# A change to a kernel

A Trainium2 kernel in raw Bass. Each change is traced through the code before it is run; then its result is given, and at the end why.

## The inputs

From the reference program:

~~~python
D_MODEL = 1024
BATCH = 1
SEQ = 256
DEPTH = 1
HEAD_DIM = 64
BLOCK = 128
N_META = 16
META_PAD = BLOCK - N_META
WINDOW = 128
ROPE_THETA = 10000.0
RMS_EPS = 1e-6
NEG_INF = -1e30
SWA_Q_HEADS = 16
SWA_KV_HEADS = 4
SWA_GROUP = SWA_Q_HEADS // SWA_KV_HEADS
SWA_WIDTH = SWA_Q_HEADS * HEAD_DIM
DIFF_HEADS = 8
DIFF_V_DIM = 2 * HEAD_DIM
DIFF_WIDTH = DIFF_HEADS * DIFF_V_DIM
D_FF = ((8 * D_MODEL // 3 + 255) // 256) * 256
QA_COLS = SWA_Q_HEADS * HEAD_DIM
KA_COLS = SWA_KV_HEADS * HEAD_DIM
VA_COLS = SWA_KV_HEADS * HEAD_DIM
QB_COLS = DIFF_HEADS * 2 * HEAD_DIM
KB_COLS = DIFF_HEADS * 2 * HEAD_DIM
VB_COLS = DIFF_WIDTH
GATE_COLS = 2 * D_MODEL
IN_COLS = QA_COLS + KA_COLS + VA_COLS + QB_COLS + KB_COLS + VB_COLS + GATE_COLS
DN_HEADS = 4
DN_DK = 128
DN_DV = 128
CONV_K = 4
CHUNK = 64
DSA_HEADS = 8
DSA_DH = 64
Q_RANK = 256
KV_RANK = 128
IDX_HEADS = 8
IDX_DIM = 64
TOPK_MAX = 256
Q_BLOCK = 128
NUM_BUCKETS = 32
MAX_DISTANCE = 128
MEM_LEN = 256
X_HEADS = 4
def setup_inputs(seed=0):
    out = dict(first_inputs(seed))
    for name, value in second_inputs(seed + 1).items():
        if name != "x":
            out[name + "_2"] = value
    return out
def setup_inputs(seed=0):
    import zlib
    import numpy as np
    out = dict(_drawn_inputs(seed))
    spreads = {}
    factors = {'attn_sink': 8.0,
     'lambda_k2': 5.773,
     'post_ffn_gain': 3.562,
     'g_mix_2': 3.544,
     'dn_norm_g_2': 8.0,
     'q_norm_g_2': 5.053,
     'kv_norm_g_2': 8.0,
     'kidx_ln_g_2': 5.594,
     'kidx_ln_b_2': 8.0,
     'g_xattn_2': 8.0,
     'g_mem_2': 8.0,
     'g_ffn_2': 6.349,
     'g_final_2': 2.798}
    for name, (base, spread) in spreads.items():
        noise = np.random.default_rng([zlib.crc32(name.encode()), seed]).standard_normal(out[name].shape)
        drawn = base * np.exp(spread * noise) if base else spread * noise
        out[name] = __import__('jax').numpy.asarray(drawn.astype(out[name].dtype))
    for name, factor in factors.items():
        out[name] = (out[name] * factor).astype(out[name].dtype)
    return out
~~~

## The kernel

This version passes the check below. Parts that the changes do not touch are left out, as marked.

~~~python
from contextlib import ExitStack
import numpy as np
import concourse.bass as bass
from concourse import mybir
F32 = mybir.dt.float32
F32R = mybir.dt.float32r
ALU = mybir.AluOpType
ACT = mybir.ActivationFunctionType
AX = mybir.AxisListType.X
MUL, ADD, SUB, MAX = ALU.mult, ALU.add, ALU.subtract, ALU.max
NEG = -1e30
NR, NM = 256, 16
# ... lines 13 to 92 left out
    def wait_ge(self, signal, *key):
        n = (signal.at.get(key[0], 1) if self.counting else signal.at[key[0]]) if key else signal.n
        if self.seen.get(signal, 0) < n:
            self.e.wait_ge(signal.sem, n)
            self.seen[signal] = n
# ... lines 98 to 120 left out
            live.append([gens.pop(0)[1], 0])
            at = 0
        at += 1
        for g in list(live):
            if g[1] % pace == 0 and next(g[0], None) is None:
                live.remove(g)
            g[1] += 1
        yield 1
STAGES = {"swa": ((0, 1, "s"), (0, 1, "s0"), (1, 0, "s1"), (1, 0, "x0"), (2, 0, "x1"), (3, 0, "n"), (4, 1, "p0"), (4, 1, "p1"),
                  (5, 1, "v"), (6, 0, "t")),
          "diff": ((0, 1, "s"), (0, 1, "s0"), (1, 0, "s1"), (1, 0, "x0"), (2, 0, "x1"), (3, -1, "c"), (4, 1, "p"), (5, 1, "v"),
                   (7, -1, "n"), (8, 1, "t"))}
HEADS = [("swa", h) for h in range(8)] + [("diff", h) for h in range(8)]
STARTS = [6, 9, 12, 15, 18, 22, 26, 30, 34, 37, 40, 43, 46, 49, 52, 55]
CROSS = [(k, 1, ("cross", h, part)) for k, h, part in (
    (3, 0, "s"), (3, 0, "x"), (4, 1, "s"), (4, 1, "x"), (4, 0, "t"), (5, 0, "o"), (5, 1, "t"), (6, 2, "s"), (6, 2, "x"),
    (6, 1, "o"), (7, 2, "t"), (8, 3, "s"), (8, 3, "x"), (8, 2, "o"), (9, 3, "t"), (10, 3, "o"))]
MIXING = (
    (),
    (),
    (),
    (),
    (('delta', 'gates0', 0), ('dsa', 'pre0', 0)),
    (),
    (('delta', 'gates1', 0), ('dsa', 'pre0b', 0), ('delta', 'gates2', 0), ('kvout',), ('dsa', 'pre0c', 0)),
    (('dsa', 'vr', 0),),
    (),
    (('delta', 'cums0', 0), ('dsa', 'pre1', 0)),
    (('delta', 'cums1', 0), ('taps', 4), ('dsa', 'pre2', 0)),
    (('delta', 'decay0', 0), ('delta', 'decay1', 0), ('taps', 6), ('dsa', 'index', 0), ('taps', 5)),
    (('convs', 4), ('convs', 5), ('taps', 7), ('taps', 8)),
    (('taps', 9), ('convs', 6)),
    (('convs', 7), ('dsa', 'pre3', 0)),
    (('dsa', 'index', 1), ('dsa', 'index', 2), ('delta', 'ssq', 1), ('taps', 10), ('taps', 11), ('dsa', 'index', 3),
     ('delta', 'kk', 0), ('delta', 'scale', 0), ('delta', 'inv', 0), ('convs', 8)),
# ... lines 156 to 164 stand in the diff
     ('convs', 3), ('delta', 'lev_c', 3), ('dsah', 0, 1), ('convs', 2), ('delta', 'lev_b', 4), ('delta', 'lev_a', 5),
     ('dsah', 0, 2), ('delta', 'lev_c', 4), ('dsah', 0, 6), ('delta', 'v', 0), ('dsah', 0, 3), ('dsah', 0, 5),
     ('delta', 'kq', 0), ('dsah', 0, 4), ('delta', 'lev_b', 5), ('dsah', 1, 6), ('dsah', 1, 2), ('dsah', 2, 0),
     ('dsah', 3, 0), ('delta', 'ssq', 0), ('dsah', 1, 3), ('dsah', 2, 1), ('delta', 'uw', 0), ('dsah', 3, 1), ('dsah', 2, 5),
     ('dsah', 2, 2), ('dsah', 1, 4), ('dsah', 4, 0), ('dsah', 5, 0), ('dsah', 2, 6), ('delta', 'chunk', 0), ('dsah', 3, 2),
     ('dsah', 1, 5), ('dsah', 2, 3), ('dsah', 3, 6), ('delta', 'chunk', 1), ('dsah', 4, 2), ('delta', 'o1', 0),
     ('dsah', 4, 1), ('delta', 'chunk', 2), ('dsah', 3, 3), ('dsah', 2, 4), ('delta', 'rn_a', 0), ('dsah', 4, 6),
     ('delta', 'chunk', 3), ('dsah', 5, 1), ('delta', 'rn_z', 0), ('dsah', 3, 4), ('delta', 'o1', 1), ('dsah', 4, 3),
     ('delta', 'rn_a', 1), ('dsah', 5, 2), ('dsah', 6, 0), ('dsah', 4, 4), ('dsah', 5, 6), ('delta', 'rn_z', 1),
     ('dsah', 3, 5), ('dsah', 6, 1), ('delta', 'rn_b', 0), ('dsah', 5, 3), ('dsah', 6, 6), ('dsah', 6, 2),
     ('delta', 'rn_b', 1), ('dsah', 6, 5), ('dsah', 4, 5), ('dsah', 7, 1), ('dsah', 5, 4), ('dsah', 6, 3)),
    (('dsah', 7, 6), ('dsah', 7, 2)),
    (('dsah', 5, 5), ('dsah', 6, 4), ('dsah', 7, 0), ('dsah', 7, 3)),
    (('dsah', 7, 4),),
    (('dsah', 7, 5),),
)
MIX = [(k - 1, 1, token) for k, tokens in enumerate(MIXING) for token in tokens]
def alike(order, i):
    a, b = [("feat", n) if form == "feat" else ("rows", {"featk": 4, "tok": 2, "rows": 4}[form] * n)
            for _, form, _, n in (order[i], order[i - HL])]
    return a == b
def schedule():
    plan, order, halves, done, behind_split = [], [], [], set(), []
    state = {"rope": 0}
    def step(*token):
        plan.append(token)
    def ahead(n=2 * HL, taken=0):
        step("ahead", len(halves) + n, len(halves) + taken)
    def take(i, j, taken=1):
        ahead(taken=taken)
        while behind_split:
            step(*behind_split.pop(0))
        halves.append((i, j))
    def unit(token, name, form, at, n=256):
        order.append((name, form, at, n))
# ... lines 200 to 424 left out
def program(nc, A, out):
    with ExitStack() as ctx:
# ... lines 427 to 475 left out
        delta_pe, delta_pc, delta_act, delta_dve, delta_pool = [signal("delta_" + n) for n in ("pe", "pc", "act", "dve", "pool")]
# ... lines 477 to 481 left out
        pools = {"all": banks, "gemm": banks[0:3], "head": banks[3:8], "big": banks[0:2], "small": banks[2:8],
                 "four": banks[4:8]}
        pools.update((f"bank{i}", [b]) for i, b in enumerate(banks))
        held = {}
        def ps(*key):
            return held[key]
# ... lines 488 to 572 left out
        NORM = {
            "n1": (X, xs0, R1, par_of("pre_mix"), "small"), "nm": (memt, xsm, R3b, par_of("g_mem"), "all"),
# ... lines 575 to 615 left out
        CF = F[:, 3108:6180]
# ... lines 617 to 619 left out
        U = slot(CF[:, 1024:2048])
        KD = slot(SC[:, 2048:3072])
        WTf = [SC[:, 1024 + 512 * c:1536 + 512 * c] for c in range(2)]
        WT = [m.rearrange("p (k n) -> p k n", k=8) for m in WTf]
        S, S2 = S1[:, 0], S1[:, 0].rearrange("p h n -> p (h n)")
        DTf, Xif, LTf, T1f, XTf = SC[:, 0:512], SC[:, 3072:3584], F[:, 9388:9900], SA[:, 1536:2048], F[:, 512:1024]
        DT, Xi, LT, T1, XT = [m.rearrange("p (k n) -> p k n", k=8) for m in (DTf, Xif, LTf, T1f, XTf)]
        CHUNKS = (slice(0, 64), slice(64, 128))
        be, gg, tmp, tmp2, tmp3, ex = [stat("dn" + n, 8) for n in ("be", "gg", "t1", "t2", "t3", "ex")]
        gc, last = stat("gc", 32), stat("last", 16)
# ... lines 630 to 666 left out
        def tensor(e, counting):
            p = Lane(e, counting)
            def claim(pool, key, *freed):
                b = next_bank(pools[pool])
                for signal_, k in b.freed:
                    p.wait_ge(signal_, k)
                b.freed = freed
                held[key] = b.t
                return b.t
# ... lines 676 to 681 left out
            def feat(o, i, j, R, n, ready, *keys):
                hi, lo = unit(i)
                c = slice(j * 128, j * 128 + 128)
# ... lines 685 to 691 left out
            def featk(B, i, part, R, ready, key):
                hi, lo = unit(i)
                p.wait_ge(lo_split, (i, part))
                for kt in range(4 * part, 4 * part + 4):
                    p.wait_ge(*ready(kt))
                    for j in range(2):
                        o, c = B[:, 256 * j:256 * j + 256], slice(j * 128, j * 128 + 128)
# ... lines 699 to 702 left out
            def wide(B, i, j, R, ready):
                hi, lo = unit(i)
                c = slice(j * 128, j * 128 + 128)
# ... lines 706 to 710 left out
            def fed(kind, f, j, part, i):
                ready = normed("nf1" if f == "f1" else "nf2")
                if j not in WIDE:
                    return pair(kind, (f, j), part, i, "four", R1, ready, (ffn_dve, (kind, f, j)))
                B = claim("four", (kind, f, j, part), (ffn_dve, (kind, f, j, part)))
                p.wait_ge(lo_split, (i, part))
                wide(B, i, part, R1, ready).then_inc(gemm(("half", i, part), ("unit", i), (kind, f, j, part)))
            def tok(B, i, t, ks, R, ready):
                hi, lo = unit(i)
                at, n, c = order[i][2][0], order[i][3], slice(128 * t, 128 * t + 128)
# ... lines 721 to 756 left out
            def first():
                B = claim("small", ("n1", "sq"), (norm_dve, ("n1", "ms", 2)))
# ... lines 759 to 761 left out
            def turnm():
                B = claim("small", ("n1", "TX"), (norm_dve, ("n1", "xv")))
                p.wait_ge(norm_dve, ("n1", "sc", 2))
                tr(B[:, 0:128], metas).then_inc(norm_pe(("n1", "TX")))
            def turnx(s, u):
                B = claim("four", (s, "T", 2 * u), (norm_dve, (s, "lo", 2 * u + 1)))
# ... lines 768 to 773 left out
            def rsb_(s):
                B = claim("four", (s, "rsb"), (norm_dve, (s, "rsb")))
                p.wait_ge(norm_pool, (s, "rs"))
                for i in range(2):
                    m = mm(B[:, 128 * i:128 * i + 128], row_scale(s)[:, i:i + 1].to_broadcast([128, 128]), ident)
# ... lines 779 to 785 left out
            def ropek(part, i):
# ... lines 787 to 791 left out
                for kt in range(4 * part, 4 * part + 4):
                    p.wait_ge(norm_dve, ("n1", "lo", kt))
                    for k in range(2):
                        o, c = ps("rope", k)[:, 0:256], slice(k * 128, k * 128 + 128)
# ... lines 796 to 809 left out
            def scores(x, t, Q, K, done):
                for c in range(2):
                    u, r = 2 * t + c, slice(64 * c, 64 * c + 64)
# ... lines 813 to 916 left out
            def mem(vals, u, part, i):
                if vals:
                    two("mem", (1, u), part, i, "four", R3b, normed("nm"), lambda t: (mem_act, (1, u, t)))
                else:
                    pair("mem", (0, u), part, i, "four", R3b, normed("nm"), (mem_act, (0, u)))
# ... lines 922 to 925 left out
            def down(f, j, part, i):
# ... lines 927 to 932 left out
                for t in (part,) if end else range(2):
                    for hf in range(2):
                        if j == 0 and part == 0:
                            claim(f"bank{2 * t + hf}", ("down", f, t, hf),
                                  (post_dve, ("p2", "v")) if f == "f1" else (fin_dve, ("x", t, hf)))
                        B = ps("down", f, t, hf)
                        c, d = slice(128 * t, 128 * t + 128), slice(512 * hf, 512 * hf + 512)
# ... lines 940 to 943 left out
                        if (t, hf) == (1, 1):
                            m.then_inc(gemm(("half", i, 0 if end else part), ("half", i, part), ("unit", i), ("down", f, j),
                                            ("down", f, 1, 1)))
                        elif end:
                            m.then_inc(gemm(("down", f, t, hf)))
# ... lines 949 to 956 left out
            def four(t, o, f):
                for h in range(4):
                    m = f(o[:, 128 * h:128 * h + 128], t, h)
                return m
            def mm(o, a, b):
                return e.matmul(o, a, b, start=True, stop=True)
            def turned64(o, i, r):
                return mm(o, i, cbf("one64")[r, :])
            def blocks(key, B, f):
# ... lines 966 to 968 left out
                second.then_inc(delta_pe(key))
            def delta(name, k):
                if name == "cums0":
                    B = claim("small", ("cums",), (delta_dve, "gc"))
                    p.wait_ge(delta_dve, "gg")
                    p.wait_ge(cb_in, 0)
                    mm(B[:, 0:8], cbf("tri"), gg)
                    mm(B[:, 8:16], cbf("same"), gg)
                    mm(B[:, 16:24], cbf("sel0"), gg)
                    mm(B[:, 24:32], cbf("sel1"), gg).then_inc(delta_pe("cums"))
                if name == "decay0":
                    B = claim("small", ("decay",), (delta_dve, "dect"))
                    blocks("decay", B, lambda o, r, q: mm(o, gg[r, q:q + 1].to_broadcast([64, 64]), cbf("low")[r, :]))
                if name == "ssq":
                    B = claim("small", ("ssq", k), (delta_dve, ("ssq", k)))
                    p.wait_ge(set_dve, "one")
                    for h in range(4):
                        p.wait_ge(conv_act, ("sq", 4 * k + h))
                        for t in range(2):
                            c = 64 * (4 * t + h)
                            m = mm(B[:, c:c + 64], XB[4 * k + h][:, 3 + 128 * t:131 + 128 * t], ones.to_broadcast([128, 64]))
                    m.then_inc(delta_pe(("ssq", k)))
                if name == "kn":
                    for t in range(2):
                        B = claim("small", ("kn", t), (delta_act, ("kd", t)))
                        four(t, B, lambda o, t, h: tr(o, KT[:, t, h, :])).then_inc(delta_pe(("kn", t)))
                if name == "v":
                    for b in range(8, 12):
                        p.wait_ge(conv_act, ("out", b))
                    for t in range(2):
                        B = claim("small", ("v", t), (delta_act, ("rv", t)))
                        four(t, B, lambda o, t, h: tr(o, CV[:, 8 + h, 128 * t:128 * t + 128])).then_inc(delta_pe(("v", t)))
                if name == "kk":
                    for b in range(4, 8):
                        p.wait_ge(conv_act, ("out", b))
                    B = claim("small", ("kk",), (delta_dve, "LT"))
                    blocks("kk", B, lambda o, r, q: mm(o, KT[:, q // 4, q % 4, r], KT[:, q // 4, q % 4, r]))
                if name == "kq":
                    for b in range(4):
                        p.wait_ge(conv_act, ("out", b))
                    B = claim("small", ("kq",), (delta_dve, "QK"))
                    blocks("kq", B, lambda o, r, q: mm(o, KT[:, q // 4, q % 4, r], QT[:, q // 4, q % 4, r]))
                if name == "xi0":
                    B = claim("small", ("xi0",), (delta_act, "xi0"))
                    p.wait_ge(delta_dve, ("xt", 0))
                    blocks("xi0", B, lambda o, r, q: turned64(o, XT[r, q, :], r))
                if name == "lev_a":
                    B = claim("small", ("t1", k), (delta_dve, ("t1", k)))
                    p.wait_ge(delta_dve, "LT")
                    p.wait_ge(*((delta_dve, ("xi", k - 1)) if k > 1 else (delta_act, "xi0")))
                    blocks(("t1", k), B, lambda o, r, q: mm(o, LT[r, q, :], Xi[r, q, :]))
                if name == "lev_b" and k < 5:
                    B = claim("small", ("xi", k), (delta_dve, ("xi", k)))
                    p.wait_ge(delta_dve, ("t1", k))
                    p.wait_ge(*((delta_act, ("xt", k - 1)) if k > 1 else (delta_dve, ("xt", 0))))
                    blocks(("xi", k), B, lambda o, r, q: mm(o, XT[r, q, :], T1[r, q, :]))
                if name == "lev_b" and k == 5:
                    B = claim("small", ("dxt", k), (delta_dve, ("xt", k)))
                    p.wait_ge(delta_dve, ("t1", k))
                    p.wait_ge(delta_act, ("xt", k - 1))
                    blocks(("xt", k), B, lambda o, r, q: mm(o, T1[r, q, :], XT[r, q, :]))
                if name == "lev_c":
                    B = claim("small", ("dxt", k), (delta_act, ("xt", k)))
                    p.wait_ge(delta_dve, ("xi", k))
                    blocks(("xt", k), B, lambda o, r, q: turned64(o, Xi[r, q, :], r))
                if name == "uw":
                    for t in range(2):
                        B = claim("small", ("U", t), (delta_act, ("U", t)))
                        p.wait_ge(delta_dve, ("xt", 5))
                        p.wait_ge(delta_act, ("rv", t))
                        for h in range(4):
                            first, second = [mm(B[r, 128 * h:128 * h + 128], XT[r, 4 * t + h, :], RV[r, t, h, :]) for r in CHUNKS]
                        first.then_inc(delta_pc(("U", t)))
                        second.then_inc(delta_pe(("U", t)))
                    banks_ = [claim("small", ("WT", c), (delta_dve, ("WT", c))) for c in range(2)]
                    p.wait_ge(delta_act, ("rk", 1))
                    for q in range(8):
                        first, second = [mm(banks_[c][:, 64 * q:64 * q + 64], RK[r, q // 4, q % 4, :], XT[r, q, :])
                                         for c, r in enumerate(CHUNKS)]
                    first.then_inc(delta_pc(("WT", 0)))
                    second.then_inc(delta_pe(("WT", 1)))
# ... lines 1050 to 1073 stand in the diff
                    second.then_inc(delta_pe(("o1", k)))
                if name == "rn_b":
                    B = claim("four", ("mix", k), (delta_dve, ("mix", k)))
                    p.wait_ge(delta_dve, ("z", k))
                    four(k, B, lambda o, t, h: tr(o, O1[:, t, h, :])).then_inc(delta_pe(("mix", k)))
            def dsa(name, k):
                if name == "vr":
                    B = claim("small", ("vr",), (dsa_dve, "vr"))
                    p.wait_ge(small_in, 0)
                    mm(B[0:8, 0:384], rb, onehot).then_inc(dsa_pe("vr"))
                if name == "pre1":
                    B = claim("small", ("cq",), (dsa_act, "cq"))
                    B2 = claim("small", ("ck",), (dsa_dve, "ck"))
                    p.wait_ge(dsa_dve, "tl")
                    for b in range(2):
                        for t in range(2):
                            m = tr(B[:, 256 * b + 128 * t:256 * b + 128 * t + 128], TL[:, t, 8 + 128 * b:136 + 128 * b])
                    m.then_inc(dsa_pe("cq"))
                    for t in range(2):
                        tr(B2[:, 128 * t:128 * t + 128], TL[:, t, 264:392])
                    for t in range(2):
                        m = tr(B2[0:64, 256 + 128 * t:384 + 128 * t], TL[:, t, 392:456])
                    m.then_inc(dsa_pe("ck"))
                if name == "pre2":
                    B = claim("small", ("cn",), (dsa_dve, "cn"))
                    p.wait_ge(dsa_dve, "ckT")
                    for t in range(2):
                        m = tr(B[:, 128 * t:128 * t + 128], ckT[:, 128 * t:128 * t + 128])
                    m.then_inc(dsa_pe("cn"))
                if name in ("pre2", "pre3"):
                    p.wait_ge(dsa_act, "cq")
                    for key, wsrc in (("qi", wqi),) if name == "pre2" else (("qu", wuq),):
                        for b in range(0, 4, 2):
                            B = claim("small", (key, b), (dsa_act, (key, b)))
                            for j in range(2):
# ... lines 1109 to 1112 left out
                if name == "index":
                    t, n = k // 2, TILES[k // 2][1]
                    for h in range(4 * (k % 2), 4 * (k % 2) + 4):
                        b0 = 64 * (h % 2)
                        B = claim("small", ("rel", t, h), (dsa_act, ("rel", t, h)))
                        p.wait_ge(dsa_act, ("qi", 2))
                        p.wait_ge(dsa_dve, "ck")
                        mm(B[:, 0:n], QI[b0:b0 + 64, h // 2, 128 * t:128 * t + 128], kiT[b0:b0 + 64, 0:n]).then_inc(
                            dsa_pe(("rel", t, h)))
            def dsah(h, part):
                if part == 0 and h % 2 == 0:
                    p.wait_ge(dsa_act, ("qu", 2))
                    pair_ = [claim("small", ("qab", i), (dsa_act, ("qab", i))) for i in (h, h + 1)]
                    for i, B in zip((h, h + 1), pair_):
                        r = slice(64 * (i % 2), 64 * (i % 2) + 64)
                        mm(B[:, 0:256], wuk[r, h // 2, :], QU[r, h // 2, :]).then_inc(dsa_pe(("qab", i)))
                if part == 1:
                    B = claim("small", ("ds", h), (dsa_dve, ("max", h)))
                    p.wait_ge(dsa_act, ("qab", h))
                    q = qab[h % 2]
                    mm(B[:, 0:128], q[:, 0:128], ckT[:, 0:128])
                    mm(B[:, 128:384], q[:, 128:256], ckT[:, :]).then_inc(dsa_pe(("ds", h)))
                if part == 3:
                    B = claim("small", ("dp", h), (dsa_dve, ("dpt", h)))
# ... lines 1137 to 1140 left out
                if part == 4:
                    B, pr = claim("small", ("ol", h), (dsa_act, ("ol", h))), prs[h % 2]
# ... lines 1143 to 1146 left out
                if part == 5 and h % 2:
                    B = claim("small", ("dm", h // 2), (dsa_dve, ("mix", h // 2)))
                    for i in (h - 1, h):
                        r0 = 64 * (i % 2)
                        p.wait_ge(dsa_act, ("ol", i))
                        mm(B[r0:r0 + 64, 0:256], wuv[:, i, :], OL[:, i % 4, :]).then_inc(dsa_pe(("dm", h // 2), ("wuv", i)))
            def xq(u, j, i):
                pair("xq", u, j, i, "big", R1, normed("nxa"), (query_act, u))
            def cross(h, part):
                if part == "s":
                    p.wait_ge(query_act, h)
                    p.wait_ge(kv_in, 0)
                    B = claim("four", ("xs", h), (cross_act, ("exp", h, 1)))
# ... lines 1160 to 1164 left out
                if part == "t":
                    B = claim("four", ("xt", h), (cross_dve, ("pt", h)))
# ... lines 1167 to 1172 left out
                if part == "o":
                    B = claim("four", ("xo", h), (cross_dve, ("ox", h)))
# ... lines 1175 to 1180 left out
            parts = {"first": first, "turn": turn, "turnx": turnx, "rsb": rsb_, "rope": rope, "ropek": ropek, "turnm": turnm, "v": v, "vt": vt, "swa": swa, "diff": diff, "gate": gate, "bsw": bsw, "bdf": bdf,
                     "out": out_, "mem": mem, "upg": upg, "upu": upu, "down": down, "tail": tail, "conv": conv, "zg": zg,
                     "delta": delta, "dsa": dsa, "dsah": dsah, "xq": xq, "cross": cross}
# ... lines 1184 to 1188 left out
        def vector(e, counting):
            d = Lane(e, counting)
            def stt(o, a, s, b, op0, op1):
                return e.scalar_tensor_tensor(out=o, in0=a, scalar=s, in1=b, op0=op0, op1=op1)
# ... lines 1193 to 1196 left out
            def split(i, k):
                d.wait_ge(hi_split, (i, k))
                e.tensor_tensor(half_of(wlo[i % HL], i, k), half_of(raw[i % RAW], i, k), f32(half_of(whi[i % HL], i, k)),
                                SUB).then_inc(lo_split(i, (i, k)))
            def rows(s):
# ... lines 1202 to 1210 left out
                for c in range(2):
                    cs = slice(512 * c, 512 * c + 512)
# ... lines 1213 to 1216 left out
            def first():
# ... lines 1218 to 1223 left out
                for c, i in ((0, 0), (0, 1), (1, 0)):
                    cs = slice(512 * c, 512 * c + 512)
# ... lines 1226 to 1229 left out
            def turnx(s, u):
                d.wait_ge(norm_act, (s, "hi", 2 * u + 1))
                for b in (2 * u, 2 * u + 1):
                    stt(R1[1][:, b, 0:256], ps(s, "T", 2 * u)[:, b % 2 * 256:b % 2 * 256 + 256], GAIN[s](b),
                        f32(R1[0][:, b, 0:256]), MUL, SUB).then_inc(norm_dve((s, "lo", b)))
# ... lines 1235 to 1251 left out
            def turn(s, pairs=(0, 2, 4, 6)):
                R, gain = NORM[s][2:4]
                for b in pairs:
                    for j in range(2):
                        d.wait_ge(norm_act, (s, "hi", b + 1))
                        stt(R[1][:, b + j, 0:256], ps(s, "T", b)[:, j * 256:(j + 1) * 256], gain(b + j),
                            f32(R[0][:, b + j, 0:256]), MUL, SUB).then_inc(norm_dve((s, "lo", b + j)))
# ... lines 1259 to 1263 left out
            def metahl():
                d.wait_ge(norm_act, ("n1", "xhi"))
                e.tensor_tensor(R1[1][:, :, 256:NT], xmeta, f32(R1[0][:, :, 256:NT]), SUB).then_inc(norm_dve(("n1", "lo", 8)))
            def setup():
# ... lines 1268 to 1275 left out
                e.tensor_tensor(lp[:, 4:5], lp[:, 2:3], lp[:, 3:4], SUB).then_inc(set_dve("dif"))
# ... lines 1277 to 1288 left out
            def vt(key, u, j):
# ... lines 1290 to 1292 left out
                c = slice(256 * u + 128 * j, 256 * u + 128 * j + 128)
# ... lines 1294 to 1300 left out
            def swa(g, part):
                x = nth["swa", g]
                e4, mx, dn, sk = E2[x % 2], head_stat(x, 0), head_stat(x, 1), head_stat(x, 2)
                if part in ("s0", "s1"):
# ... lines 1305 to 1313 left out
                    c = slice(2 * t, 2 * t + 2)
# ... lines 1315 to 1334 left out
                if part == "t":
                    d.wait_ge(head_act, ("oh", x))
                    e.tensor_tensor(R3a[1][:, g, :], ps("O", x)[:, 0:256], f32(R3a[0][:, g, :]), SUB).then_inc(
                        head_dve(("ol", x)))
            def diff(h, part):
# ... lines 1340 to 1348 left out
                if part == "c":
# ... lines 1350 to 1353 left out
                    stt(sk[:, 2:4], sk[:, 0:2], nlam, one, MUL, MUL).then_inc(head_dve(("lam", x)))
                    stt(sk[:, 4:6], one, 1e-6, one, MUL, MUL).then_inc(head_dve(("eps", x)))
                    d.wait_ge(head_dve, ("lam", x))
                    for t in range(2):
                        stt(e4[:, 2 * t, 0:NT], e4[:, 2 * t + 1, 0:NT], sk[:, 2 + t:3 + t], e4[:, 2 * t, 0:NT], MUL, ADD).then_inc(
# ... lines 1359 to 1365 left out
                if part == "v":
                    d.wait_ge(head_act, ("sq", x))
                    stt(s4[:, 2:4], s4[:, 0:2], 1.0 / 128, sk[:, 4:6], MUL, ADD).then_inc(head_dve(("ms", x)))
# ... lines 1369 to 1373 left out
                if part == "t":
# ... lines 1375 to 1377 left out
                    stt(R3b[1][:, h, :], ps("O", x)[:, 256:512], subg, f32(R3b[0][:, h, :]), MUL, SUB).then_inc(
                        head_dve(("ol", x)))
            def bsw(u, j, i):
                if j:
# ... lines 1382 to 1384 left out
                    stt(g, g, 1.0, ps("bsw", u)[:, :], ADD, MUL).then_inc(merge_dve(("bs", u)))
            def bdf(u, part, i):
                if part:
# ... lines 1388 to 1390 left out
                    stt(GS[:, u, :], g, 1.0, ps("bdf", u)[:, :], ADD, MUL).then_inc(merge_dve(("bd", u)))
# ... lines 1392 to 1406 left out
            def chunk2(t):
# ... lines 1408 to 1410 left out
                for k in range(2):
                    c = slice(512 * k, 512 * k + 512)
                    stt(jv[:, c], ps("down", "f1", t, k)[:, :], stat(("p2", t), 5)[:, 4:5], rowg["p2"][:, c], MUL, MUL).then_inc(
                        post_dve(("p2", "v"), ("p2", t, k)))
                for k in range(2):
                    c = slice(512 * k, 512 * k + 512)
                    d.wait_ge(post_dve, ("p2", t, k))
                    e.tensor_tensor(X[:, t, c], X[:, t, c], jv[:, c], ADD).then_inc(post_dve(("p2", t)))
            def chunk(u):
                c = slice(256 * u, 256 * u + 256)
                d.wait_ge(g1_in, 0)
                for t in range(2):
                    jv = junk["p1"][:, 1024 + 1024 * t:2048 + 1024 * t]
                    d.wait_ge(post_pool, ("p1", t))
                    stt(jv[:, c], ps("w_out", u // 2, t)[:, 256 * (u % 2):256 * (u % 2) + 256], stat(("p1", t), 5)[:, 4:5], rowg["p1"][:, c], MUL,
# ... lines 1426 to 1450 left out
            def upu(f, j, part, i):
                if j in WIDE:
                    summed("u", f, j, part)
                if part:
# ... lines 1455 to 1465 left out
                    e.tensor_tensor(r[2], r[0][:, 512:1024].rearrange("p (b n) -> p b n", b=2), f32(r[1]), SUB).then_inc(
# ... lines 1467 to 1475 left out
            def taps(b):
# ... lines 1477 to 1480 left out
                for k in range(3):
                    if k:
                        d.wait_ge(conv_dve)
                    stt(CV[:, b, :], XB[b][:, k:k + 256], par("conv", 4 * b + k), CV[:, b, :], MUL, ADD).then_inc(conv_dve(b))
            def zg(u, part, i):
                if part and order[i][2][0]:
                    for t in range(2):
                        d.wait_ge(zg_act, t)
                        stt(Z[:, t, :], Z[:, t, :], 1.0, ps("zg", u, t)[:, :], ADD, MUL).then_inc(zg_dve(t))
            def delta(name, k):
# ... lines 1491 to 1503 left out
                if name == "gates2":
                    d.wait_ge(delta_act, "ln")
                    stt(tmp3, tmp, 0.0, tmp3, MAX, ADD).then_inc(delta_dve("sp"))
                    d.wait_ge(delta_dve, "sp")
                    for t in range(2):
                        stt(gg[:, 4 * t:4 * t + 4], tmp3[:, 4 * t:4 * t + 4], -1.0, ex[:, 0:4], MUL, MUL).then_inc(
                            delta_dve("gg"))
                if name == "cums0":
                    d.wait_ge(delta_pe, "cums")
# ... lines 1513 to 1515 left out
                    e.tensor_tensor(edl, gc[:, 8:16], gc[:, 0:8], SUB).then_inc(delta_dve("edl"))
                if name == "decay0":
                    d.wait_ge(kv_out, 0)
                    d.wait_ge(delta_pc, "decay")
                    d.wait_ge(delta_pe, "decay")
                    e.tensor_tensor(DT, eight_of(ps("decay")), rep(cbf("mu"), 8), ADD).then_inc(delta_dve("dect"))
                if name == "ssq":
                    d.wait_ge(delta_pe, ("ssq", k))
# ... lines 1524 to 1534 left out
                        ts(epsq, sums, 128 * 4e-6, 128 * 4e-12, MUL, ADD).then_inc(delta_dve(("ssq", 0)))
                if name == "kk":
                    d.wait_ge(delta_pc, "kk")
                    d.wait_ge(delta_pe, "kk")
                    d.wait_ge(delta_act, "dts")
                    e.tensor_tensor(LTf, ps("kk")[:, :], DTf, MUL).then_inc(delta_dve("LT"))
                if name == "kq":
                    d.wait_ge(delta_pc, "kq")
                    d.wait_ge(delta_pe, "kq")
                    e.tensor_tensor(DTf, ps("kq")[:, :], DTf, MUL).then_inc(delta_dve("QK"))
                if name == "inv":
                    d.wait_ge(delta_dve, "LT")
                    e.tensor_tensor(XT, LT, rep(cbf("lev", 0, 64), 8), MUL).then_inc(delta_dve("xt0"))
                    d.wait_ge(delta_dve, "xt0")
                    e.tensor_tensor(XT, rep(cbf("one64"), 8), XT, SUB).then_inc(delta_dve(("xt", 0)))
                if name == "lev_a":
                    d.wait_ge(delta_pc, ("t1", k))
                    d.wait_ge(delta_pe, ("t1", k))
                    e.tensor_tensor(T1, eight_of(ps("t1", k)), rep(cbf("lev", 64 * k, 64), 8), MUL).then_inc(delta_dve(("t1", k)))
                if name == "lev_b" and k < 5:
                    d.wait_ge(delta_pc, ("xi", k))
                    d.wait_ge(delta_pe, ("xi", k))
                    d.wait_ge(delta_act, "xi0")
                    e.tensor_tensor(Xif, Xif, ps("xi", k)[:, :], SUB).then_inc(delta_dve(("xi", k)))
                if name == "lev_b" and k == 5:
                    d.wait_ge(delta_pc, ("xt", k))
                    d.wait_ge(delta_pe, ("xt", k))
                    e.tensor_tensor(XTf, XTf, ps("dxt", k)[:, :], SUB).then_inc(delta_dve(("xt", k)))
                if name == "v":
                    d.wait_ge(delta_pool, "rn")
                    e.tensor_tensor(rn, rn, ssq, MUL).then_inc(delta_dve("root"))
                if name == "uw":
                    for c in range(2):
                        d.wait_ge((delta_pc, delta_pe)[c], ("WT", c))
                        e.tensor_copy(WTf[c], ps("WT", c)[:, :]).then_inc(delta_dve(("WT", c)))
# ... lines 1570 to 1590 stand in the diff
                    d.wait_ge(delta_act, ("o", 2 * k + 1))
                    e.tensor_tensor(flat(O1, k), flat(O1, k), ps("o1", k)[:, :], ADD).then_inc(delta_dve(("o1", k)))
                if name == "rn_a":
                    k4 = slice(4 * k, 4 * k + 4)
                    d.wait_ge(delta_dve, ("o1", k))
                    for h in (2, 3):
                        ttr(SQ[:, k, h, :], O1[:, k, h, :], O1[:, k, h, :], 1.0, 0.0, MUL, ADD, so[:, 4 * k + h:4 * k + h + 1]).then_inc(
                            delta_dve(("so", k)))
                    d.wait_ge(delta_dve, ("so", k))
                    d.wait_ge(delta_act, ("so", k))
                    stt(so[:, k4], so[:, k4], 4.0 / 128, epsq[:, k4], MUL, ADD).then_inc(delta_dve(("ms", k)))
                if name == "rn_z":
                    d.wait_ge(delta_pool, ("ro", k))
                    d.wait_ge(zg_dve, 1)
                    for h in range(4):
                        stt(O1[:, k, h, :], O1[:, k, h, :], ro[:, 4 * k + h:4 * k + h + 1], Z[:, k, 128 * h:128 * h + 128], MUL,
                            MUL).then_inc(delta_dve(("z", k)))
                if name == "rn_b":
                    r = slice(128 * k, 128 * k + 128)
                    d.wait_ge(delta_act, ("mh", k))
                    stt(R3a[1][:, 0:4, r], ps("mix", k)[:, :].rearrange("p (h n) -> p h n", h=4), par("dn_norm"),
                        f32(R3a[0][:, 0:4, r]), MUL, SUB).then_inc(delta_dve(("mix", k)))
            def dsa(name, k):
                if name == "vr":
                    d.wait_ge(dsa_pe, "vr")
                    ts(vr, ps("vr")[0:8, 0:384], 8.0).then_inc(dsa_dve("vr"))
                if name == "pre0":
                    d.wait_ge(tail_dve, 1)
                    e.tensor_reduce(mn, TL[:, :, 392:456], AX, ADD).then_inc(dsa_dve("mn"))
                    d.wait_ge(dsa_dve)
                    ts(mn, mn, 1.0 / 64).then_inc(dsa_dve("mean"))
                    d.wait_ge(dsa_dve)
                    for t in range(2):
                        ts(TL[:, t, 392:456], TL[:, t, 392:456], mn[:, t:t + 1], None, SUB).then_inc(dsa_dve("centred"))
                if name == "pre0b":
# ... lines 1626 to 1644 left out
                if name == "index":
# ... lines 1646 to 1651 left out
                    for h in range(4 * (k % 2), 4 * (k % 2) + 4):
                        s = wix[:, 8 * t + h:8 * t + h + 1]
                        d.wait_ge(dsa_act, ("rel", t, h))
                        if h == 0:
                            stt(acc, rel[0][:, 0:n], s, cbf("causal", o, n), MUL, ADD).then_inc(dsa_dve(("acc", t, 0)))
                        else:
                            d.wait_ge(dsa_dve, ("acc", t, h - 1))
                            stt(acc, rel[h % 4][:, 0:n], s, acc, MUL, ADD).then_inc(dsa_dve(("acc", t, h)))
                if name == "top":
# ... lines 1661 to 1671 left out
            def dsah(h, part):
                er, mx = ers[h % 3], stat(("dsa", h % 3), 8)
# ... lines 1674 to 1694 left out
                if part == 5 and h % 2:
                    d.wait_ge(dsa_act, ("mh", h // 2))
                    e.tensor_tensor(R3a[1][:, 4 + h // 2, :], ps("dm", h // 2)[:, 0:256], f32(R3a[0][:, 4 + h // 2, :]),
                                    SUB).then_inc(dsa_dve(("mix", h // 2)))
            def add(w, u, t):
                name = {"a1": "w_out_2", "a2": "w_xo_2"}[w]
                c = slice(512 * u, 512 * u + 512)
# ... lines 1702 to 1709 left out
            def cross(h, part):
                er, mx = EX[h % 2], stat(("x", h % 2), 8)
                if part == "s":
# ... lines 1713 to 1717 left out
                    stt(mx[:, 2:4], mx[:, 0:2], -1.0, row_scale("nxa"), MUL, MUL).then_inc(cross_dve(("neg", h)))
# ... lines 1719 to 1730 left out
                if part == "o":
                    d.wait_ge(cross_act, ("oh", h))
                    e.tensor_tensor(R3a[1][:, 2 * h:2 * h + 2, :], ps("xo", h)[:, :].rearrange("p (b n) -> p b n", b=2),
                                    f32(R3a[0][:, 2 * h:2 * h + 2, :]), SUB).then_inc(cross_dve(("ox", h)))
            def final():
                def added(t, hf):
                    c = slice(512 * hf, 512 * hf + 512)
                    d.wait_ge(gemm, ("down", "f2", t, hf))
                    stt(X[:, t, c], ps("down", "f2", t, hf)[:, :], row_scale("nf2")[:, t:t + 1], X[:, t, c], MUL, ADD).then_inc(
                        fin_dve(("x", t, hf)))
# ... lines 1741 to 1744 left out
                def mean(t):
# ... lines 1746 to 1748 left out
                    stt(s[:, 1:2], s[:, 4:5], 1.0 / 1024, s[:, 0:1], MUL, ADD).then_inc(fin_dve(("ms", t)))
                def gained(hf):
                    c = slice(512 * hf, 512 * hf + 512)
                    d.wait_ge(fin_dve, ("x", 1, hf))
                    d.wait_ge(g3_in, 0)
                    e.tensor_tensor(xg[1][:, c], X[:, 1, c], rowf[:, c], MUL).then_inc(fin_dve(("xg", hf)))
# ... lines 1755 to 1764 left out
                for hf in range(2):
                    c = slice(512 * hf, 512 * hf + 512)
                    d.wait_ge(fin_pool, 1)
                    d.wait_ge(fin_dve, ("xg", hf))
                    ts(xg[1][:, c], xg[1][:, c], stat(("fin", 1), 5)[:, 2:3]).then_inc(fin_dve(("y", 1, hf)))
            e.memset(half, -0.5).then_inc(set_dve("half"))
            e.memset(ones, 1.0).then_inc(set_dve("one"))
            parts = {"split": split, "rows": rows, "first": first, "turn": turn, "turnx": turnx, "stat": stat_, "rsb": rsb_, "chunk": chunk, "chunk2": chunk2, "upg": upg, "setup": setup, "rotate": rotate, "metax": metax, "metahl": metahl, "vt": vt, "swa": swa, "diff": diff,
                     "bsw": bsw, "bdf": bdf, "post": post, "upu": upu, "zc": zc, "tail": tail, "taps": taps, "zg": zg,
                     "delta": delta, "dsa": dsa, "dsah": dsah, "add": add, "squares": squares, "cross": cross, "final": final}
# ... lines 1775 to 1777 left out
        def scalar(e, counting):
# ... lines 1779 to 1786 left out
            def rows(s):
# ... lines 1788 to 1793 left out
                for c in range(2):
                    cs = slice(512 * c, 512 * c + 512)
# ... lines 1796 to 1954 left out
            def convs(b):
# ... lines 1956 to 1965 left out
            def delta(name, k):
# ... lines 1967 to 1976 left out
                if name == "cums1":
                    a.wait_ge(delta_dve, "gc")
                    act(eg, gc[:, 0:8], ACT.Exp).then_inc(delta_act("eg"))
                    act(last, gc[:, 16:32], ACT.Exp).then_inc(delta_act("last"))
# ... lines 1981 to 1991 left out
                if name == "kn":
# ... lines 1993 to 1995 left out
                    for t in range(2):
                        a.wait_ge(delta_pe, ("kn", t))
                        for h in range(4):
                            k4 = 4 * t + h
                            act(RK[:, t, h, :], ps("kn", t)[:, 128 * h:128 * h + 128], scale=eg[:, k4:k4 + 1]).then_inc(
                                delta_act(("rk", t)))
                            act(KD[:, t, h, :], ps("kn", t)[:, 128 * h:128 * h + 128], scale=edl[:, k4:k4 + 1]).then_inc(
                                delta_act(("kd", t)))
                if name == "v":
                    a.wait_ge(delta_dve, "root")
                    for t in range(2):
                        a.wait_ge(delta_pe, ("v", t))
# ... lines 2008 to 2010 left out
                if name == "xi0":
                    a.wait_ge(delta_pc, "xi0")
                    a.wait_ge(delta_pe, "xi0")
                    act(Xif, ps("xi0")[:, :]).then_inc(delta_act("xi0"))
                if name == "lev_c":
                    a.wait_ge(delta_pc, ("xt", k))
                    a.wait_ge(delta_pe, ("xt", k))
                    act(XTf, ps("dxt", k)[:, :]).then_inc(delta_act(("xt", k)))
                if name == "uw":
                    for t in range(2):
                        a.wait_ge(delta_pc, ("U", t))
                        a.wait_ge(delta_pe, ("U", t))
                        act(flat(U, t), ps("U", t)[:, :]).then_inc(delta_act(("U", t)))
                if name == "chunk" and k:
                    t, r = k // 2, slice(64 * (k % 2), 64 * (k % 2) + 64)
                    a.wait_ge(delta_pe, ("qs", k))
                    a.wait_ge(delta_pe, ("ssq", 0))
# ... lines 2028 to 2035 left out
                if name == "rn_b":
                    r = slice(128 * k, 128 * k + 128)
                    a.wait_ge(delta_pe, ("mix", k))
                    act(R3a[0][:, 0:4, r], ps("mix", k)[:, :].rearrange("p (h n) -> p h n", h=4), scale=par("dn_norm")).then_inc(
                        delta_act(("mh", k)))
            def dsa(name, k):
# ... lines 2042 to 2070 left out
            def dsah(h, part):
                er, mx = ers[h % 3], stat(("dsa", h % 3), 8)
# ... lines 2073 to 2116 left out
            def final():
                for t in range(2):
                    for hf in range(2):
                        c = slice(512 * hf, 512 * hf + 512)
                        a.wait_ge(fin_dve, ("x", t, hf))
                        act(F[:, 1024 * t + 512 * hf:1024 * t + 512 * hf + 512], X[:, t, c], ACT.Square,
                            accum_out=stat(("fin", t), 5)[:, 3 + hf:4 + hf]).then_inc(fin_act((t, hf)))
                for hf in range(2):
                    c = slice(512 * hf, 512 * hf + 512)
                    a.wait_ge(fin_pool, 0)
                    a.wait_ge(fin_pool, ("xg", hf))
                    act(xg[0][:, c], xg[0][:, c], scale=stat(("fin", 0), 5)[:, 2:3]).then_inc(fin_act(("y", 0, hf)))
# ... lines 2129 to 2135 left out
            parts = {"split": split, "rows": rows, "turn": turn, "turnx": turnx, "stat": stat_, "setup": setup, "rope": rope, "roped": roped, "first": first, "late": late, "metahl": metahl, "swap": swap, "v": v, "swa": swa,
                     "diff": diff, "gate": gate, "merge": merge, "mem": mem, "psq": psq, "post": post, "upg": upg, "upu": upu, "conv": conv,
                     "convs": convs, "zg": zg, "delta": delta, "dsa": dsa, "dsah": dsah, "squares": squares, "xq": xq, "cross": cross,
# ... lines 2139 to 2142 left out
        def gpsimd(e, counting):
# ... lines 2144 to 2185 left out
            def merge(u):
                for j in range(2):
                    pool.wait_ge(merge_act, (u, j))
                    e.tensor_tensor(R2[1][:, 2 * u + j, :], GS[:, u, 256 * j:256 * j + 256], f32(R2[0][:, 2 * u + j, :]),
                                    SUB).then_inc(merge_pool(("mg", 2 * u + j)))
# ... lines 2191 to 2216 left out
            def kvin():
                pool.wait_ge(kv_out, 0)
                pool.wait_ge(delta_pc, ("o1", 1))
                pool.wait_ge(delta_pe, ("o1", 1))
                e.dma_start(SC[:, :], kept).then_inc(kv_in(0), 16)
            def taps(b):
# ... lines 2223 to 2231 left out
            def delta(name, k):
# ... lines 2233 to 2235 left out
                if name == "rn_a":
                    k4 = slice(4 * k, 4 * k + 4)
                    pool.wait_ge(delta_dve, ("ms", k))
                    power(ro[:, k4], so[:, k4]).then_inc(delta_pool(("ro", k)))
            def dsa(name, k):
# ... lines 2241 to 2265 left out
            def final():
# ... lines 2267 to 2271 left out
                for hf in range(2):
                    c = slice(512 * hf, 512 * hf + 512)
                    pool.wait_ge(fin_dve, ("x", 0, hf))
                    e.tensor_tensor(xg[0][:, c], X[:, 0, c], rowf[:, c], MUL).then_inc(fin_pool(("xg", hf)))
# ... lines 2276 to 2283 left out
            parts = {"rows": rows, "first": first, "merge": merge, "rotate": rotate, "swa": swa, "diff": diff, "between": between, "post": post, "cbload": cbload, "smallload": smallload,
                     "kvout": kvout, "kvin": kvin, "taps": taps, "delta": delta, "dsa": dsa, "dsah": dsah, "stat": stat_, "g3load": g3load, "final": final}
# ... lines 2286 to 2288 left out
        def sync(e, counting):
# ... lines 2290 to 2308 left out
            for t, hf in ((0, 0), (0, 1), (1, 0)):
                c = slice(512 * hf, 512 * hf + 512)
                s.wait_ge(fin_dve if t else fin_act, ("y", t, hf))
                e.dma_start(o_d[:, t, c], xg[t][:, c]).then_inc(stored((t, hf)), 16)
# ... lines 2313 to 2364 left out
    given.update(params=params, const_a=const_a, const_b=const_b)
# ... lines 2366 to 2374 left out
~~~

## The check

Each version is built for the chip and then run in the instruction-level simulator with its race detector on. The run must end, and the outputs must be finite and agree with the reference within bounds. A version can fail by a data race, a semaphore race, a deadlock, NaN or inf, wrong values, a read of memory that it has not written, or a refusal by the build. The simulator fills memory that was never written with NaN and refuses most reads of bytes that still belong to an earlier tile.

## Change 1, to the kernel above

~~~diff
--- before.py
+++ after.py
@@ -156,9 +156,9 @@
     (('dsa', 'top', 0), ('dsa', 'top', 1)),
     (('taps', 0), ('dsa', 'top', 2), ('delta', 'xi0', 0)),
     (('convs', 10),),
-    (('delta', 'lev_a', 1), ('dsa', 'top', 3), ('delta', 'kn', 0), ('taps', 2), ('delta', 'lev_b', 1), ('taps', 1)),
-    (('delta', 'lev_c', 1), ('delta', 'lev_a', 2), ('dsa', 'top', 7), ('dsa', 'top', 6)),
-    (('dsa', 'top', 4), ('convs', 11), ('convs', 0)),
+    (('delta', 'lev_a', 1), ('dsa', 'top', 3), ('delta', 'kn', 0), ('taps', 2), ('taps', 1)),
+    (('delta', 'lev_b', 1), ('dsa', 'top', 7), ('dsa', 'top', 6)),
+    (('delta', 'lev_c', 1), ('delta', 'lev_a', 2), ('dsa', 'top', 4), ('convs', 11), ('convs', 0)),
     (('delta', 'lev_b', 2), ('convs', 9)),
     (('dsa', 'top', 5), ('delta', 'lev_a', 3), ('delta', 'lev_c', 2), ('taps', 3), ('dsa', 'bias', 0)),
     (('delta', 'lev_b', 3), ('dsah', 0, 0), ('dsah', 1, 1), ('convs', 1), ('dsah', 1, 0), ('delta', 'lev_a', 4),
@@ -1050,24 +1050,30 @@
                 if name == "chunk":
                     t, r = k // 2, slice(64 * (k % 2), 64 * (k % 2) + 64)
                     if k:
-                        B = claim("small", ("ws", k), (delta_dve, ("u", k)))
-                        p.wait_ge(delta_dve, ("S", k - 1))
+                        B = claim("small", ("ws", k), (delta_dve, ("u", k, 1)))
                         p.wait_ge(delta_dve, ("WT", k % 2))
-                        four(t, B, lambda o, t, h: mm(o[r], WT[k % 2][:, 4 * t + h, :], S[:, h, :])).then_inc(delta_pe(("ws", k)))
+                        for h in range(4):
+                            p.wait_ge(delta_dve, ("S", k - 1, h if k > 1 else 0))
+                            mm(B[r, 128 * h:128 * h + 128], WT[k % 2][:, 4 * t + h, :], S[:, h, :]).then_inc(delta_pe(("ws", k)))
                         B = claim("small", ("qs", k), (delta_act, ("o", k)))
                         four(t, B, lambda o, t, h: mm(o[r], QT[:, t, h, r], S[:, h, :])).then_inc(delta_pe(("qs", k)))
-                        if k < 3:
-                            p.wait_ge(delta_dve, ("u", k))
                     else:
                         p.wait_ge(delta_act, ("U", 0))
                     if k < 3:
-                        B = claim("small", ("S", k), (delta_dve, ("S", k)))
                         p.wait_ge(delta_act, ("kd", 1))
-                        four(t, B, lambda o, t, h: mm(o, KD[r, t, h, :], U[r, t, h, :])).then_inc(delta_pe(("S", k)))
+                        if k == 0:
+                            B = claim("small", ("S", 0), (delta_dve, ("S", 0, 0)))
+                            four(t, B, lambda o, t, h: mm(o, KD[r, t, h, :], U[r, t, h, :])).then_inc(delta_pe(("S", 0)))
+                        for hf in range(2 if k else 0):
+                            B = claim("small", ("S", k, hf), (delta_dve, ("S", k, 2 * hf + 1)))
+                            p.wait_ge(delta_dve, ("u", k, hf))
+                            for h in (2 * hf, 2 * hf + 1):
+                                m = mm(B[:, 128 * h:128 * h + 128], KD[r, t, h, :], U[r, t, h, :])
+                            m.then_inc(delta_pe(("S", k, hf)))
                 if name == "o1":
                     B = claim("small", ("o1", k), (delta_dve, ("o1", k)))
                     p.wait_ge(delta_dve, "QK")
-                    p.wait_ge(delta_dve, ("u", 2 * k + 1))
+                    p.wait_ge(delta_dve, ("u", 2 * k + 1, 1))
                     for h in range(4):
                         first, second = [mm(B[r, 128 * h:128 * h + 128], DT[r, 4 * k + h, :], U[r, k, h, :]) for r in CHUNKS]
                     first.then_inc(delta_pc(("o1", k)))
@@ -1570,21 +1576,24 @@
                 if name == "chunk":
                     t, r = k // 2, slice(64 * (k % 2), 64 * (k % 2) + 64)
                     if k:
+                        u = U[r, t].rearrange("p h n -> p (h n)")
                         d.wait_ge(delta_pe, ("ws", k))
-                        u = U[r, t].rearrange("p h n -> p (h n)")
-                        e.tensor_tensor(u, u, ps("ws", k)[r, :], SUB).then_inc(delta_dve(("u", k)))
+                        for hf in range(2):
+                            c = slice(256 * hf, 256 * hf + 256)
+                            e.tensor_tensor(u[:, c], u[:, c], ps("ws", k)[r, c], SUB).then_inc(delta_dve(("u", k, hf)))
                     else:
                         d.wait_ge(delta_pe, ("ssq", 0))
                         e.memset(O1[0:64, 0].rearrange("p h n -> p (h n)"), 0.0).then_inc(delta_dve("o0"))
                     if k < 3:
-                        d.wait_ge(delta_pe, ("S", k))
                         if k == 0:
+                            d.wait_ge(delta_pe, ("S", 0))
                             d.wait_ge(delta_pe, ("WT", 1))
-                            e.tensor_copy(S2, ps("S", 0)[:, :]).then_inc(delta_dve(("S", 0)))
+                            e.tensor_copy(S2, ps("S", 0)[:, :]).then_inc(delta_dve(("S", 0, 0)))
                         for h in range(4 if k else 0):
+                            d.wait_ge(delta_pe, ("S", k, h // 2))
                             c = 8 * (k % 2) + 4 * t + h
-                            stt(S[:, h, :], S[:, h, :], last[:, c:c + 1], ps("S", k)[:, 128 * h:128 * h + 128], MUL,
-                                ADD).then_inc(delta_dve(("S", k)))
+                            stt(S[:, h, :], S[:, h, :], last[:, c:c + 1], ps("S", k, h // 2)[:, 128 * h:128 * h + 128], MUL,
+                                ADD).then_inc(delta_dve(("S", k, h)))
                 if name == "o1":
                     d.wait_ge(delta_pc, ("o1", k))
                     d.wait_ge(delta_pe, ("o1", k))
~~~

### Trace

1. The diff, hunk by hunk.
 - MIXING: `('delta','lev_b',1)` leaves the end of its group and opens the next one. `lev_c 1` and `lev_a 2` move one group later, ahead of `top 4` and `convs 11`. Buffers: T1, Xi, XT, LT and "small" banks.
 - Tensor chunk: the ws bank is freed by `("u", k, 1)`. The ws matmuls wait per head on `("S", k-1, h)`, and `delta_pe(("ws", k))` fires four times. For k=1,2, S is split over two "small" banks, `("S", k, 0)` and `("S", k, 1)`.
 - o1: waits on `("u", 2k+1, 1)`.
 - Vector chunk: the u subtraction is cut into two 256-column halves. The S update waits per half and increments per head under `("S", k, h)`.

2. MIXING: is the level order kept? The sequence is now lev_a 1, kn, lev_b 1, top 7/6, lev_c 1, lev_a 2, top 4, lev_b 2. Each level's a, b, c order is unchanged. lev_b 1 on PE waits on `(delta_dve, ("t1", 1))` and `("xt", 0)`, both issued earlier on DVE. lev_c 1 waits on `("xi", 1)`, which DVE makes in lev_b 1. lev_a 2 waits on `("xi", 1)` as well.

3. Can lev_a 2 overwrite T1 while lev_b 1 still reads it? DVE writes T1 after `d.wait_ge(delta_pe, ("t1", 2))`. That matmul is issued after the xi 1 matmuls on PE, and the Trainium skill (TensorE page) states that matmuls start and complete in program order. The same argument covers XT: ACT writes it after `("xt", 1)`, which is later on PE than lev_b 1's reads. The blocks carry a delta_pc increment on one half and a delta_pe on the other, and consumers wait on both. The relative order of taps and convs tokens is unchanged, and lev_c 1 on ACT needs only PE work that precedes it. No cycle arises from the regrouping.

4. Key names: does every waited key exist?
 - k=1 waits `("S", 0, 0)` for every head, since `h if k > 1 else 0`. DVE issues `delta_dve(("S", 0, 0))` on the copy.
 - k=2 and k=3 wait `("S", 1, h)` and `("S", 2, h)` for h=0..3, issued by the loop for k=1,2.
 - Claims are freed by `("S", k, 1)` and `("S", k, 3)`, both issued, and by `("u", k, 1)`, issued for k=1..3.
 - o1 waits `("u", 1, 1)` and `("u", 3, 1)`, which exist.
 - PSUM names: `ps("S", 0)` matches `claim(..., ("S", 0), ...)`, and `ps("S", k, h // 2)` matches `("S", k, hf)`.
 The printed lines hold no user of the old `("S", k)` or `("u", k)` on delta_dve. Lines 2028 to 2035 of the scalar chunk are left out and cannot be checked.

5. Repeated key `("ws", k)`: does DVE start after one head or four? The signal class is left out. The printed loops that reuse one key, such as `delta_act(("rk", t))` over four heads followed by one wait on `("rk", 1)`, need the last count to be the recorded one. With the last count, DVE subtracts only after all four heads of ws have landed. That also keeps DVE off the ws bank while PE still writes it.

6. Run chunk 1 (t=0, r=64:128).
 - PE claims ws, waits WT 1, waits `("S", 0, 0)`, and issues four matmuls to `B[64:128, 128h:128h+128]`. It claims qs and issues four matmuls reading all of S. It claims S half 0, waits `("u", 1, 0)`, and issues heads 0 and 1 into columns 0:256. It claims S half 1, waits `("u", 1, 1)`, and issues heads 2 and 3 into columns 256:512.
 - DVE waits ws, writes u columns 0:256 and then 256:512, then for h=0,1 waits `("S", 1, 0)` and for h=2,3 waits `("S", 1, 1)`.
 Heads 2hf and 2hf+1 of U occupy columns 256hf to 256hf+255, so each PE read is covered by its half's wait.

7. Does DVE overwrite S head 0 while qs still reads it? DVE waits `delta_pe ("S", 1, 0)`. That matmul is issued after all four qs matmuls and completes after them. WAR closed for every head.

8. DVE's own RAW on S: the k=1 stt reads S written by the k=0 `tensor_copy`, with no direct wait between them. The Trainium skill (VectorE page) warns that such a same-engine read needs a semaphore. Here the chain goes through PE: ws 1 waited `("S", 0, 0)`, and DVE waits on a later PE increment. For k=2, ws 2 waited all four `("S", 1, h)` before S 2, so the chain covers each head.

9. Chunk 2 (t=1, r=0:64): does u read U[0:64, 1] after ACT wrote it? DVE waits only on ws 2, so a PE wait on `(delta_act, ("U", 1))` must come earlier. After U 0 and U 1 the "small" claims are WT 0, WT 1, ds 3, then a claim in `dsah 1 4`, then qab 4 and qab 5. If next_bank cycles the six banks (its body is left out), qab 5 takes U 1's bank and waits on `("U", 1)`. All of this stands before chunk 0, so the added claims do not move it.

10. PE reading U half 0 while DVE writes half 1: different bytes of SBUF. In PSUM, PE writes the S half bank while DVE reads ws. These banks are claimed apart, and a reused bank waits on its freed signal. Each half has its own bank, so DVE reading half 0 never meets PE writing half 1. All matmuls use start=True with no accumulation, so no has_written state matters.

11. Deadlock over banks: a chunk with k=1,2 now claims four (ws, qs, S half 0, S half 1) of six. Freeing them needs DVE in the same token and ACT's `("o", k)` after qs. The extra claim shifts the rotation: after `dsah 4 1` claims ds 4, chunk 2 takes four, `dsah 3 3` one and `dsah 2 4` one, and that sixth reuses ds 4's bank, waiting on `("max", 4)`. Could max stand in DVE's later part 6 or 2? For h=1, part 1 is followed by far more than six claims (lev_a 4, lev_c 3, lev_b 4, lev_a 5, lev_c 4, v) before parts 6 and 2, and the passing version gets through. So max belongs to part 1, ahead of chunk 2 on DVE. dp 1 similarly sees six claims (ds 2, U 0, U 1, WT 0, WT 1, ds 3) before its part 4, so dpt belongs to part 3.

12. Last trip, k=3: ws waits `("S", 2, 0..3)`, qs follows, no S work. DVE does both u halves. o1 1 waits `("u", 3, 1)`, and the `("u", 2, ·)` increments are earlier on the same FIFO engine. Operand legality: the u subtraction has one SBUF and one PSUM input, and the stt has the S head, a pointer scalar in SBUF and one PSUM tensor. Both are allowed, with matching 64- or 128-partition ranges.

13. Weighing: no fault found in the printed lines. The riskiest new access is the per-half S update on DVE against the qs reads of S, closed by `d.wait_ge(delta_pe, ("S", k, h // 2))` behind in-order matmuls. What remains is the unseen scalar chunk lines and the bank rotation. The forecast is a pass.

Verdict before the run: it passes the check (chance of passing: 88 in 100).

### Result

The version passed the check.

## Why change 1 passed

A near version failed with a data race:

~~~text
PsumBankConflict: PSUM bank conflict (core 0): DVE READ(ps6) and the earlier PE WRITE(ps6) both use PSUM bank 6, partitions 64-95, and nothing orders them: the earlier instruction is PE instruction #4275 and engine DVE is only synchronized with PE instructions through #4273.
Prior Instruction I-4967 :  PE Matmult out=[dt.float32@ps6_set+33152:[[512, 64], [1, 128]]] in=[dt.float32@F_set+384:[[11264, 128], [1, 128]], dt.float32@SC_set+1728:[[4096, 128], [1, 64]]] start_tensor_calc=True stop_tensor_calc=True tile_size=(128, 64) tile_position=(0, 64)  update:S[delta_pe]++1
[cut]
~~~

From that version to this one (the hunks that bear on the fault; 2 others are left out):

~~~diff
--- before.py
+++ after.py
@@ -1055,5 +1055,5 @@
                         for h in range(4):
                             p.wait_ge(delta_dve, ("S", k - 1, h if k > 1 else 0))
-                            mm(B[r, 128 * h:128 * h + 128], WT[k % 2][:, 4 * t + h, :], S[:, h, :]).then_inc(delta_pe(("ws", k, h // 2)))
+                            mm(B[r, 128 * h:128 * h + 128], WT[k % 2][:, 4 * t + h, :], S[:, h, :]).then_inc(delta_pe(("ws", k)))
                         B = claim("small", ("qs", k), (delta_act, ("o", k)))
                         four(t, B, lambda o, t, h: mm(o[r], QT[:, t, h, r], S[:, h, :])).then_inc(delta_pe(("qs", k)))
@@ -1574,7 +1578,7 @@
                     if k:
                         u = U[r, t].rearrange("p h n -> p (h n)")
+                        d.wait_ge(delta_pe, ("ws", k))
                         for hf in range(2):
                             c = slice(256 * hf, 256 * hf + 256)
-                            d.wait_ge(delta_pe, ("ws", k, hf))
                             e.tensor_tensor(u[:, c], u[:, c], ps("ws", k)[r, c], SUB).then_inc(delta_dve(("u", k, hf)))
                     else:
~~~

The subtraction is cut into two column halves, but both halves stay in one PSUM bank: `claim("small", ("ws", k), ...)` holds all four heads. It could break if DVE read columns 0:256 while PE still wrote heads 2 and 3. `d.wait_ge(delta_pe, ("ws", k))` stands before the loop over `hf`, and all four matmuls increment under that one key, so the wait covers head 3. The kernel before the change had one increment after the four matmuls.

The near version keyed the increment `("ws", k, h // 2)` and waited per half. Its message fits chunk 1: output offset 33152 = 64 × 512 + 384, the fourth head; stationary offset 1728 = 1536 + 3 × 64, also head 3. DVE was synchronized only through #4273, two matmuls before #4275, likely head 1, so the reader is likely the first half's subtraction. Disjoint columns do not help. The deciding rule is on the Trainium skill's PSUM page: two engines must be kept apart by bank and 32-partition quadrant, not by address. The message applies it to bank 6, partitions 64-95.

S, by contrast, may be consumed by halves, because `claim("small", ("S", k, hf), ...)` gives each half its own bank.

The trace in hindsight. The forecast was right. Step 5 decided it: waiting for the last increment "also keeps DVE off the ws bank while PE still writes it". Step 10 closes the same risk for S with separate banks. Step 13 ranks the S update against the qs reads as riskiest; the near run failed at the ws bank instead.

Step 1 is false in "leaves the end of its group": `('taps', 1)` followed `lev_b 1` there.

Step 9 is false in "so a PE wait on `(delta_act, ("U", 1))` must come earlier": the token `('delta', 'o1', 0)` stands before chunk 2, and there DVE itself runs `d.wait_ge(delta_act, ("o", 2 * k + 1))`, an increment that ACT makes in chunk 1, after its `uw` copies. That wait already covers `("U", 1)`, whichever bank `qab 5` takes.

Step 5 leaned on the left-out signal class; the near message, synchronized through the second of that half's two increments, supports it. Steps 9 and 11 assumed a cyclic `next_bank`, and step 4 left part of the scalar chunk unseen; the pass shows no race or deadlock from these in the simulator, while the chip was not run.

To carry over. When a consumer is split to start on part of a PSUM tile, check whether the producer still writes the same bank and quadrant: if it does, order the two, for example by a wait for its last write there, or keep the parts apart, for example by giving each part its own bank.
